# A change to a kernel

A Trainium2 kernel in raw Bass. Each change is traced through the code before it is run; then its result is given, and at the end why.

## The inputs

From the reference program:

~~~python
D_MODEL = 1024
BATCH = 1
SEQ = 512
DEPTH = 1
DEC_BATCH = 8
DEC_SEQ = 16
PAST_LEN = 512
CHUNK = 64
MIX_WIDTH = D_MODEL
HEAD_DIM = 64
ATT_WIDTH = D_MODEL // 2
ATT_HEADS = ATT_WIDTH // HEAD_DIM
CONV_CH = MIX_WIDTH - ATT_WIDTH
CONV_WIDTH = 31
IN_COLS = 3 * ATT_WIDTH + 2 * CONV_CH
Q_BLOCK = 128
PEER_HEADS = 8
PEER_KEY_DIM = 256
PEER_HALF = PEER_KEY_DIM // 2
N_KEYS = 128
N_EXPERTS = N_KEYS * N_KEYS
PEER_TOPK = 16
PEER_TOKEN_BLOCK = 256
EPS = 1e-6
kernel_name = "hybrid_stickbreak_conformer_peer_stream_step"
_drawn_inputs = setup_inputs
def setup_inputs(seed: int = 0) -> dict:
    key = jax.random.key(seed)
    ks = jax.random.split(key, 20)
    f32 = jnp.float32
    nrm = lambda k, shape, s: jax.random.normal(k, shape, f32) * s
    return {
        "x_prompt": nrm(ks[0], (BATCH, SEQ, D_MODEL), 1.0),
        "x_sample": nrm(ks[1], (DEC_BATCH, DEC_SEQ, D_MODEL), 1.0),
        "cache_k": nrm(ks[2], (DEPTH, DEC_BATCH, ATT_HEADS, PAST_LEN, HEAD_DIM), 1.0),
        "cache_v": nrm(ks[3], (DEPTH, DEC_BATCH, ATT_HEADS, PAST_LEN, HEAD_DIM), 1.0),
        "state_conv": nrm(ks[4], (DEPTH, DEC_BATCH, CONV_WIDTH - 1, CONV_CH), 0.5),
        "norm1_g": 1.0 + nrm(ks[5], (DEPTH, D_MODEL), 0.02),
        "w_in": nrm(ks[6], (DEPTH, D_MODEL, IN_COLS), D_MODEL ** -0.5),
        "q_norm_g": 1.0 + nrm(ks[7], (DEPTH, HEAD_DIM), 0.02),
        "k_norm_g": 1.0 + nrm(ks[8], (DEPTH, HEAD_DIM), 0.02),
        "conv_w": nrm(ks[9], (DEPTH, CONV_WIDTH, CONV_CH), CONV_WIDTH ** -0.5),
        "conv_b": nrm(ks[10], (DEPTH, CONV_CH), 0.01),
        "conv_ln_g": 1.0 + nrm(ks[11], (DEPTH, CONV_CH), 0.02),
        "conv_ln_b": nrm(ks[12], (DEPTH, CONV_CH), 0.01),
        "w_out": nrm(ks[13], (DEPTH, MIX_WIDTH, D_MODEL), MIX_WIDTH ** -0.5),
        "norm2_g": 1.0 + nrm(ks[14], (DEPTH, D_MODEL), 0.02),
        "peer_wq": nrm(ks[15], (DEPTH, D_MODEL, PEER_HEADS * PEER_KEY_DIM), D_MODEL ** -0.5),
        "peer_keys": nrm(ks[16], (DEPTH, 2, N_KEYS, PEER_HALF), PEER_HALF ** -0.5),
        "peer_u": nrm(ks[17], (DEPTH, N_EXPERTS, D_MODEL), D_MODEL ** -0.5),
        "peer_v": nrm(ks[18], (DEPTH, N_EXPERTS, D_MODEL), 0.5),
    }
def setup_inputs(seed=0):
    import zlib
    import numpy as np
    out = dict(_drawn_inputs(seed))
    spreads = {}
    factors = {'q_norm_g': 10.691,
     'k_norm_g': 8.655,
     'conv_b': 2.738,
     'conv_ln_b': 11.359,
     'conv_ln_g': 2.724,
     'norm2_g': 2.699}
    for name, (base, spread) in spreads.items():
        noise = np.random.default_rng([zlib.crc32(name.encode()), seed]).standard_normal(out[name].shape)
        drawn = base * np.exp(spread * noise) if base else spread * noise
        out[name] = __import__('jax').numpy.asarray(drawn.astype(out[name].dtype))
    for name, factor in factors.items():
        out[name] = (out[name] * factor).astype(out[name].dtype)
    return out
~~~

## The kernel

This version passes the check below. Parts that the changes do not touch are left out, as marked.

~~~python
from contextlib import ExitStack
import concourse.bass as bass
from concourse import mybir
F32 = mybir.dt.float32
BF16 = mybir.dt.bfloat16
U32 = mybir.dt.uint32
ALU = mybir.AluOpType
ACT = mybir.ActivationFunctionType
AX_X = mybir.AxisListType.X
P = 128
D = 1024
DC = D // P
SEQ = 512
DEC_B, DEC_T = 8, 16
PAST = 512
HEADS, HD = 8, 64
AW = HEADS * HD
CC = AW // P
# ... lines 19 to 22 left out
PH, PK = 8, 16
NKEY = 128
UNITS = 2 * PH
PICKS = PH * PK
GRP = 4
NGRP = PICKS // GRP
NEG = -3.0e38
MASKED = -1.0e30
NT = 1 + SEQ // P
PASSES = [[0, 1], [2, 3, 4]]
TMAX = max(len(t) for t in PASSES) * P
GATE, CONVA, KEY, VAL, QRY = 4, 3, 1, 2, 0
# ... lines 35 to 41 stand in the diff
    for p, tiles in enumerate(PASSES):
        n0 = p * WPP
        if p == 0:
            items += [("wload", 0), ("wload", 1)]
        items += [("norm", p, u) for u in tiles] + [("fence", "norm", p)]
        body = []
        for j, blk in enumerate(BLOCKS):
            body += [("proj", p, blk, u) for u in tiles]
            body.append(("wload", n0 + j + 2))
        body.append(("projend", p))
        body.append(("fence", "proj", p))
        for h in range(HEADS):
# ... lines 54 to 60 stand in the diff
        out, done = [], 0
        for i, it in enumerate(body):
            out.append(it)
            if i in slots:
                upto = -(-TAPS * (slots.index(i) + 1) // len(slots))
                out += taps[done:upto]
                done = upto
        items += out
        items += [("ln", p), ("fence", "att", p)]
        items += [("out", p, u) for u in tiles] + [("outend", p), ("fence", "out", p)]
        items += [("wload", n0 + 7), ("wload", n0 + 8)]
        for m in range(UNITS):
            items.append(("query", p, m))
            if m % 4 == 3:
                n = n0 + 7 + m // 4 + 2
                if n < 2 * WPP:
# ... lines 77 to 114 stand in the diff
    def nth(it):
        return kinds[it[0]].index(it) + 1
    projs = kinds["proj"]
    turned = [it for it in projs if it[2] in TURNED]
    xusers = [it for it in items if it[0] in ("norm", "out")]
    slot_in_pass = {u: (p, i) for p, tiles in enumerate(PASSES) for i, u in enumerate(tiles)}
    def count(of, upto, blocks):
        return sum(1 for it in of[:upto] if it[2] in blocks)
    ctx = ExitStack()
    with ctx:
        def sb(name, shape, dt=F32):
            return ctx.enter_context(nc.sbuf_tensor(name, shape, dt))
        def sem(name):
            return ctx.enter_context(nc.semaphore(name))
# ... lines 129 to 135 left out
        mixT = sb("mixT", [P, DC, TMAX])
# ... lines 137 to 157 left out
        rstd = sb("rstd", [P, 2, NT])
        rstd2 = sb("rstd2", [P, NT])
        hs8 = sb("hs8", [P, HEADS])
        idx = sb("idx", [P, NT * PICKS], U32)
        gates = sb("gates", [P, NT * PICKS])
        idx_u = sb("idx_u", [P, 2, GRP], U32)
        idx_v = sb("idx_v", [P, 2, GRP], U32)
        dots = sb("dots", [P, 2, GRP])
        gelu = sb("gelu", [P, 2, GRP])
        coef = sb("coef", [P, 2, GRP])
        small = sb("small", [P, 3 * PH])
        qT = q_or_top[:, :].rearrange("p (c t) -> p c t", c=CC)
        HALF_TOP = CC * TMAX // 2
        sv = q_or_top[:, 0:HALF_TOP].rearrange("p (t m k) -> p t m k", t=3, m=UNITS)
        si = q_or_top[:, HALF_TOP:2 * HALF_TOP].bitcast(U32).rearrange("p (t m k) -> p t m k", t=3, m=UNITS)
# ... lines 173 to 186 left out
        sig = work[:, 0:1536].rearrange("p (a d) -> p a d", a=3)
# ... lines 188 to 193 left out
        lnsq = work[:, 0:CC * TMAX].rearrange("p (c t) -> p c t", c=CC)
# ... lines 195 to 197 left out
        cand = work[:, 0:2048].rearrange("p (h c) -> p h c", h=PH)
        eq = work[:, 2048:4096].rearrange("p (j a) -> p j a", a=PK)
        hflat = hT[:, :, :].rearrange("p c t -> p (c t)")
        tv = hflat[:, 0:128].rearrange("p (h k) -> p h k", h=PH)
        tp = hflat[:, 128:256].bitcast(U32).rearrange("p (h k) -> p h k", h=PH)
        ta = hflat[:, 256:384].bitcast(U32)
        tb = hflat[:, 384:512].bitcast(U32)
        taf = hflat[:, 512:640]
        tbf = hflat[:, 640:768]
        sif = hflat[:, 768:1024].rearrange("p (m k) -> p m k", m=UNITS)
        i0 = hflat[:, 1024:1152]
        i1 = hflat[:, 1152:1280]
        te = hflat[:, 1280:1408].rearrange("p (h k) -> p h k", h=PH)
# ... lines 211 to 227 left out
        norm_sq = sem("norm_sq")
        norm_rstd = sem("norm_rstd")
        norm_tr = sem("norm_tr")
        norm_ev = sem("norm_ev")
# ... lines 232 to 237 stand in the diff
        turn_src = sem("turn_src")
        turn_mm = sem("turn_mm")
        turn_ev = sem("turn_ev")
        turn_out = [sem("turn_out0"), sem("turn_out1")]
# ... lines 242 to 256 left out
        ln_dve = sem("ln_dve")
        ln_act = sem("ln_act")
# ... lines 259 to 271 left out
        pick_shift = sem("pick_shift")
        pick_exp = sem("pick_exp")
        pick_done = sem("pick_done")
# ... lines 275 to 292 left out
        def last(kind, p, of=None):
# ... lines 294 to 296 left out
        for n, it in enumerate(turned):
# ... lines 298 to 304 left out
        def fence(eng, stage, p):
            if stage == "norm":
                eng.wait_ge(norm_ev, 2 * last("norm", p))
                eng.wait_ge(norm_rstd, 2 * last("norm", p))
            if stage == "proj":
                n = last("proj", p)
                nt = last(None, p, turned)
                eng.wait_ge(proj_read_act, count(projs, n, (GATE, KEY, VAL, QRY)))
                eng.wait_ge(proj_read_dve, count(projs, n, (CONVA,)))
                eng.wait_ge(turn_src, nt)
                eng.wait_ge(turn_ev, nt)
                eng.wait_ge(turn_mm, nt)
                for s in range(2):
                    mine = [outs_by_slot[i][0] for i in range(nt) if i % 2 == s]
                    if mine[-1]:
# ... lines 320 to 326 stand in the diff
                eng.wait_ge(out_h2, last("out", p))
                for n in (last("out", p) - 1, last("out", p)):
                    wait_stored(eng, x1_out, n)
                    wait_stored(eng, h2_out, n)
            if stage == "query":
                eng.wait_ge(top_done, last("query", p))
                eng.wait_ge(score_mm, last("query", p))
            if stage == "pick":
                eng.wait_ge(pick_done, last("pick", p))
                eng.wait_ge(pick_exp, last("pick", p))
        def wait_stored(eng, sems, n):
            eng.wait_ge(sems[(n - 1) % 2], 16 * ((n + 1) // 2))
        def wslot(n):
            return wbuf[:, n % 2, :, :]
        def wait_weights(eng, n):
            eng.wait_ge(w_in_slot[n % 2], 16 * (n // 2 + 1))
        def z_banks(p, h):
            return 3 * (h % 2)
        block = ctx.enter_context(nc.Block())
        @block.sync
        def _(sp):
            def load_params():
# ... lines 349 to 356 left out
                sp.dma_start(kg_bc[:, :], k_norm_g.to_broadcast([P, HD])).then_inc(params_in, 16)
            def load_late_params():
# ... lines 359 to 361 left out
                sp.dma_start(g2_bc[:, :], norm2_g.to_broadcast([P, D])).then_inc(hist_in, 16)
                sp.dma_start(conv_sample[0, :, 0:HIST - DEC_T, :],
                             state_conv[0, :, DEC_T:HIST, :]).then_inc(hist_in, 16)
            def load_x(it):
                m = xusers.index(it)
                u = it[2]
                if it[0] == "norm" and m >= 2 and xusers[m - 2][0] == "norm":
                    sp.wait_ge(norm_sq, nth(xusers[m - 2]))
                    sp.wait_ge(norm_tr, nth(xusers[m - 2]))
                if it[0] == "out" and m >= 2 and xusers[m - 2][0] == "out":
                    sp.wait_ge(out_h2, nth(xusers[m - 2]))
                    wait_stored(sp, x1_out, nth(xusers[m - 2]))
                sp.dma_start(xs[:, m % 2, :], tile_of(x_prompt, x_sample, u)).then_inc(x_in[m % 2], 16)
            def load_w(n):
                p, j = divmod(n, WPP)
                if n >= 2:
                    pp, jj = divmod(n - 2, WPP)
                    if jj < 5:
                        sp.wait_ge(proj_mm, pp * len(projs) * 0 + max(
# ... lines 381 to 393 left out
            def store_proj(it):
                _, p, blk, u = it
                if blk == VAL:
                    sp.wait_ge(proj_read_act, count(projs, nth(it), (GATE, KEY, VAL, QRY)))
                    if u == 0:
                        for b in range(DEC_B):
                            sp.dma_start(v_sample[0, b].rearrange("h t d -> t h d"),
                                         v_sb[DEC_T * b:DEC_T * b + DEC_T, 0, :].rearrange(
                                             "p (h d) -> p h d", h=HEADS)).then_inc(v_out, 16)
                    else:
                        sp.dma_start(v_prompt[0, 0, :, (u - 1) * P:u * P, :].rearrange("h t d -> t h d"),
                                     v_sb[:, u, :].rearrange("p (h d) -> p h d", h=HEADS)).then_inc(v_out, 16)
                if blk in TURNED:
# ... lines 407 to 411 left out
                    if blk == KEY and u == 0:
                        for b in range(DEC_B):
                            sp.dma_start(k_sample[0, b].rearrange("h t d -> t h d"),
                                         src[DEC_T * b:DEC_T * b + DEC_T, :].rearrange(
                                             "p (h d) -> p h d", h=HEADS)).then_inc(turn_out[n % 2], 16)
                    elif blk == KEY:
                        sp.dma_start(k_prompt[0, 0, :, (u - 1) * P:u * P, :].rearrange("h t d -> t h d"),
                                     src.rearrange("p (h d) -> p h d", h=HEADS)).then_inc(turn_out[n % 2], 16)
# ... lines 420 to 440 left out
            def store_out(it):
                n, u = nth(it), it[2]
                sp.wait_ge(out_add, n)
                sp.dma_start(x1_dram[u], xs[:, xusers.index(it) % 2, :]).then_inc(x1_out[(n - 1) % 2], 16)
                sp.wait_ge(out_h2, n)
                sp.dma_start(h2_dram[u], h2s[:, n % 2, :]).then_inc(h2_out[(n - 1) % 2], 16)
            def load_peer_rows(t):
# ... lines 448 to 450 left out
                else:
                    sp.wait_ge(kturn_mm, DEC_B * (HEADS // 2))
# ... lines 453 to 458 left out
            def store_y(t):
                sp.wait_ge(y_read, t + 1)
                sp.dma_start(tile_of(y_prompt, y_sample, t), tok_rows[:, 2 + t % 2, :]).then_inc(y_out[t % 2], 16)
            for i, it in enumerate(items):
# ... lines 463 to 479 left out
                elif kind == "kturn":
                    c, b = it[1:]
                    if b == DEC_B - 1:
                        if c + 1 < HEADS // 2:
                            load_cache(c + 1, "k")
                elif kind == "att" and it[1] == 0 and it[2] % 2 == 0 and it[2] >= 2:
                    c = it[2] // 2 + 1
                    if 2 <= c < HEADS // 2:
# ... lines 488 to 490 left out
                elif kind == "out":
                    if it[2] == PASSES[it[1]][0]:
                        load_x(it)
                        load_x(("out", it[1], PASSES[it[1]][1]))
                    elif it[2] != PASSES[it[1]][1]:
                        load_x(it)
# ... lines 497 to 505 stand in the diff
            sp.wait_ge(v_out, 16 * (DEC_B + NT - 1))
            for s in range(2):
                sp.wait_ge(turn_out[s], tot[s])
        @block.gpsimd
        def _(pool):
# ... lines 511 to 534 left out
            def gathers(g, half, n, tile_picked):
                for which, (stage, filled, free, landed, rows, table) in enumerate((
# ... lines 537 to 541 left out
                    nc.gpsimd.tensor_copy(stage[:, half, :], idx[:, bass.ds(n * GRP, GRP)]).then_inc(filled, 1)
                    pool.wait_ge(filled, n + 1)
                    nc.gpsimd.nop(nofuse=True)
                    for k in range(GRP):
# ... lines 546 to 548 left out
                        ).then_inc(landed[half], 16)
            picks = kinds["pick"]
            for t in range(NT):
                pool.wait_ge(pick_done, nth(("pick", slot_in_pass[t][0], t)))
# ... lines 553 to 560 left out
        def _(pe):
# ... lines 562 to 580 left out
            def norm(it):
# ... lines 582 to 590 left out
            def proj(it):
                _, p, blk, u = it
                n = nth(it)
                ts = slot_in_pass[u][1]
                wn = p * WPP + BLOCKS.index(blk)
                wait_weights(pe, wn)
                if n >= 5:
                    before = projs[n - 5]
                    if before[2] == CONVA:
                        pe.wait_ge(proj_read_dve, count(projs, n - 4, (CONVA,)))
                    else:
                        pe.wait_ge(proj_read_act, count(projs, n - 4, (GATE, KEY, VAL, QRY)))
# ... lines 603 to 616 left out
            def kturn(it):
                _, c, b = it
# ... lines 619 to 627 left out
            def scores(p, h):
                n = HEADS * p + h + 1
                zb = z_banks(p, h)
# ... lines 631 to 669 left out
            def weigh(p, h):
                n = HEADS * p + h + 1
                zb = z_banks(p, h)
# ... lines 673 to 685 left out
                else:
# ... lines 687 to 693 left out
                    for kb in range(4):
                        q0 = max(kb - 1, 0) * P
                        z = bank(zb + min(kb, 2))
                        base = (2 * P if kb == 3 else 0) - q0
                        for j in range(kb, 4):
                            qj = max(j - 1, 0) * P
# ... lines 700 to 705 stand in the diff
                orow = bank(zb)[lo:lo + HD, :]
                if p == 0:
                    pe.wait_ge(vc_in[c % 2], 16 * DEC_B * (c // 2 + 1))
                    pe.matmul(orow[:, 0:P], v_sb[:, 0, head], wts[:, KR * P:(KR + 1) * P], start=True, stop=False,
# ... lines 710 to 725 left out
            def ln(p):
# ... lines 727 to 733 left out
                pe.wait_ge(ln_act, 7 * p + 1)
# ... lines 735 to 738 left out
            def out_mms(it):
                _, p, u = it
                n, ts = nth(it), slot_in_pass[u][1]
# ... lines 742 to 760 left out
            def query(p, m):
# ... lines 762 to 780 left out
            def add_experts(half, n, closes=False, landed=None):
                pe.wait_ge(diag_done, n + 1)
                pe.wait_ge(v_in[half], landings(n) if landed is None else landed)
# ... lines 784 to 800 left out
            def add(t, g):
# ... lines 802 to 804 left out
            for i, it in enumerate(items):
# ... lines 806 to 810 left out
                elif kind == "fence":
                    fence(pe, it[1], it[2])
                    if it[1] == "norm" and it[2] == 0:
                        history()
                elif kind == "proj":
                    proj(it)
                    before = projs[nth(it) - 2] if nth(it) >= 2 else None
                    if before and before[1] == it[1] and before[2] in TURNED:
                        turn(before)
                elif kind == "projend":
                    turn(("proj", it[1], BLOCKS[-1], PASSES[it[1]][-1]))
                elif kind == "kturn":
                    kturn(it)
                elif kind == "att":
                    scores(it[1], it[2])
                    if it[2] >= 1:
# ... lines 827 to 832 stand in the diff
                    out_mms(it)
                    if it[2] != PASSES[it[1]][0]:
                        out_turn(kinds["out"][nth(it) - 2])
                elif kind == "outend":
                    out_turn(("out", it[1], PASSES[it[1]][-1]))
                elif kind == "query":
                    query(it[1], it[2])
# ... lines 840 to 843 left out
                elif kind == "add":
                    add(it[1], it[2])
# ... lines 846 to 851 left out
        def _(act):
# ... lines 853 to 861 left out
            def then(ins):
                steps[0] += 1
                ins.then_inc(act_step, 1)
                act.wait_ge(act_step, steps[0])
# ... lines 866 to 869 left out
            def norm(it):
# ... lines 871 to 877 left out
                rms(stat[:, 0:1], 1.0 / D, rstd[:, 0, u:u + 1]).then_inc(norm_rstd, 1)
                act.wait_ge(norm_rstd, 2 * n - 1)
                nc.scalar.mul(rstd[:, 1, u:u + 1], rstd[:, 0, u:u + 1], -1.0).then_inc(norm_rstd, 1)
            def proj(it):
                _, p, blk, u = it
                n, ts = nth(it), slot_in_pass[u][1]
                b = bank(n % 4)
                if blk == CONVA:
                    return
                act.wait_ge(proj_mm, n)
# ... lines 888 to 894 stand in the diff
                    r = count(projs, n, (KEY, QRY))
                    if r >= 3:
                        act.wait_ge(raw_used, r - 2)
                    nc.scalar.activation(raw[:, r % 2, :], b, ACT.Copy, scale=rstd[:, 0, u:u + 1]).then_inc(proj_read_act, 1)
                    act.wait_ge(head_ms, r)
                    rms(hs8[:, :], 1.0 / HD, hs8[:, :]).then_inc(head_rstd, 1)
            def turn_copy(it):
                _, p, blk, u = it
                n, ts = turned.index(it), slot_in_pass[u][1]
                act.wait_ge(turn_mm, n + 1)
                src = bank(4 + n % 2).rearrange("p (c t) -> p c t", c=CC)
                if blk == KEY:
                    ins = nc.scalar.copy(kT[:, :, u * P:(u + 1) * P], src)
                elif blk == QRY:
# ... lines 909 to 916 left out
            def weights(p, h):
# ... lines 918 to 927 left out
                nc.scalar.activation(w, z, ACT.Exp).then_inc(att_w, 1)
            def head_copy(p, h):
                n = HEADS * p + h + 1
                t = len(PASSES[p]) * P
                lo = HD * (h % 2)
                act.wait_ge(att_o, n)
                nc.scalar.copy(mixT[lo:lo + HD, h // 2, 0:t], bank(z_banks(p, h))[lo:lo + HD, 0:t]).then_inc(att_ev, 1)
            def softplus_tail(p, h):
                n = HEADS * p + h + 1
                if p == 0:
                    z, s = bank(z_banks(p, h), 2)[:, 0:(KR + 2) * P], soft[:, 0:(KR + 2) * P]
                else:
                    z = bank(z_banks(p, h), 3).rearrange("p (a t) -> p a t", a=3)[:, :, 0:TMAX]
# ... lines 941 to 944 left out
                use("exp ln")
                then(nc.scalar.activation(s, z, ACT.Abs))
                then(nc.scalar.activation(s, s, ACT.Exp, scale=-1.0))
# ... lines 948 to 966 stand in the diff
                act.wait_ge(out_add, n)
                first = it[2] == PASSES[it[1]][0]
                if n >= 3:
# ... lines 970 to 975 left out
            def out_copy(it):
                n, ts = nth(it), slot_in_pass[it[2]][1]
                act.wait_ge(out_tr, n)
                for j in range(2):
                    nc.scalar.copy(hT[:, 4 * j:4 * j + 4, ts * P:(ts + 1) * P],
# ... lines 981 to 988 left out
            def pick(it):
                n = nth(it)
                act.wait_ge(pick_shift, n)
                use("exp ln")
                nc.scalar.activation(te, te, ACT.Exp).then_inc(pick_exp, 1)
            def gelu_group(half, n):
# ... lines 995 to 997 left out
                nc.scalar.activation(gelu[:, half, :], dots[:, half, :], ACT.Gelu).then_inc(gelu_done, 1)
            def diag_group(half, n):
# ... lines 1000 to 1002 left out
                for k in range(GRP):
                    ins = nc.scalar.activation(diag[:, half, k, :], ident[:, :], ACT.Copy,
                                               scale=coef[:, half, k:k + 1])
                ins.then_inc(diag_done, 1)
            def y_copy(t):
                act.wait_ge(v_used, NGRP * (t + 1))
                act.wait_ge(seeded, t + 1)
                nc.scalar.copy(tok_rows[:, 2 + t % 2, :], y_ps).then_inc(y_read, 1)
# ... lines 1011 to 1019 stand in the diff
                elif kind == "norm":
                    norm(it)
                elif kind == "fence":
                    fence(act, it[1], it[2])
                    if it[1] == "norm" and it[2] == 0:
# ... lines 1025 to 1031 left out
                elif kind == "proj":
                    proj(it)
                    before = projs[nth(it) - 2] if nth(it) >= 2 else None
                    if before and before[1] == it[1] and before[2] in TURNED:
                        turn_copy(before)
                elif kind == "projend":
                    turn_copy(("proj", it[1], BLOCKS[-1], PASSES[it[1]][-1]))
                elif kind == "kturn":
                    c, b = it[1:]
                    if b % 2 == 0:
                        act.wait_ge(kturn_mm, nth(it))
                        if c >= 1 and b == 0:
                            act.wait_ge(att_z, 2 * c)
                        nc.scalar.copy(kTc[:, b, :, :].rearrange("p r k -> p (r k)"),
                                       bank(2)).then_inc(kturn_ev_act, 1)
                elif kind == "att":
# ... lines 1048 to 1058 stand in the diff
                    out(it)
                    if it[2] != PASSES[it[1]][0]:
                        out_copy(kinds["out"][nth(it) - 2])
                elif kind == "outend":
# ... lines 1063 to 1070 stand in the diff
                    diag_group(it[2] % 2, NGRP * it[1] + it[2])
                elif kind == "peerloop":
                    t = it[1]
                    use("gelu")
                    with act.Fori(NGRP // 2 * t + 1, NGRP // 2 * (t + 1) - 1) as i:
# ... lines 1076 to 1083 stand in the diff
            v = nc.vector
            def then(ins):
                steps[0] += 1
                ins.then_inc(dve_step, 1)
                dve.wait_ge(dve_step, steps[0])
            def setup():
                then(v.memset(eps_t[:, :], EPS))
                then(v.memset(neg_ones[:, :], -1.0))
                then(v.memset(mean_ones[:, :], 1.0 / AW))
                then(v.memset(convP[:, :, 0:HIST], 0.0))
                dve.wait_ge(setup_tr, 1)
                v.tensor_copy(par[:, 0:NPR - 1], bank(4)[:, 0:NPR - 1])
                v.tensor_scalar(par[:, NPR - 1:NPR], bank(4)[:, NPR - 1:NPR], float(HD) ** -0.5, None, ALU.mult)
# ... lines 1097 to 1100 left out
            def norm(it):
                n, u = nth(it), it[2]
                ts = slot_in_pass[u][1]
                dve.wait_ge(norm_tr, n)
                for j in range(2):
                    src = bank(2 * (n % 2) + j).rearrange("p (c t) -> p c t", c=4)
                    v.tensor_tensor(hT[:, 4 * j:4 * j + 4, ts * P:(ts + 1) * P], src,
                                    par[:, 4 * j:4 * j + 4].unsqueeze(2).to_broadcast([P, 4, P]),
                                    ALU.mult).then_inc(norm_ev, 1)
# ... lines 1110 to 1112 left out
                    if outs_by_slot[n - 2][0]:
                        dve.wait_ge(turn_out[n % 2], outs_by_slot[n - 2][0])
            def proj(it):
# ... lines 1116 to 1128 stand in the diff
                    dve.wait_ge(proj_read_dve, count(projs, n, (CONVA,)))
                    dve.nop().then_inc(turn_src, 1)
                elif blk in (KEY, QRY):
                    t = turned.index(it)
                    r = count(projs, n, (KEY, QRY))
                    dve.wait_ge(proj_read_act, count(projs, n, (GATE, KEY, VAL, QRY)))
                    src = raw[:, r % 2, :]
                    then(v.tensor_tensor(sqr, src, src, ALU.mult))
                    v.tensor_reduce(hs8[:, :], sqr.rearrange("p (h d) -> p h d", h=HEADS), AX_X,
                                    ALU.add).then_inc(head_ms, 1)
                    dve.wait_ge(head_rstd, r)
                    turn_slot_free(t)
                    dst = tsrc[:, t % 2, :].rearrange("p (h d) -> p h d", h=HEADS)
# ... lines 1142 to 1144 left out
                    if blk == KEY:
                        dve.wait_ge(raw_used, r)
                        v.tensor_tensor(dst, dst, kg_bc[:, :].unsqueeze(1).to_broadcast([P, HEADS, HD]),
                                        ALU.mult).then_inc(turn_src, 1)
# ... lines 1149 to 1151 left out
            def conv(p, w):
# ... lines 1153 to 1166 left out
                for i, (c, src, acc) in enumerate(parts):
                    if w:
                        dve.wait_ge(conv_step, base + len(parts) * (w - 1) + i + 1)
                        v.scalar_tensor_tensor(out=acc, in0=src, scalar=tapw[:, c, w:w + 1], in1=acc,
                                               op0=ALU.mult, op1=ALU.add).then_inc(conv_step, 1)
                    else:
                        v.tensor_scalar(acc, src, tapw[:, c, 0:1], par[:, DC + c:DC + c + 1], ALU.mult,
                                        ALU.add).then_inc(conv_step, 1)
            def att(p, h):
# ... lines 1176 to 1187 left out
                ins = v.scalar_tensor_tensor(out=l, in0=z, scalar=0.0, in1=s, op0=ALU.max, op1=ALU.add)
                if p == 0:
                    then(ins)
                    for r in range(KR - 2, -1, -1):
                        ins = v.tensor_tensor(lsum[:, r * P:(r + 1) * P], lsum[:, r * P:(r + 1) * P],
                                              lsum[:, (r + 1) * P:(r + 2) * P], ALU.add)
                        if r:
                            then(ins)
                ins.then_inc(att_l, 1)
            def ln(p):
                t = len(PASSES[p]) * P
                c4 = mixT[:, CC:2 * CC, 0:t]
# ... lines 1200 to 1215 stand in the diff
            def out(it):
                n, u, m = nth(it), it[2], xusers.index(it)
                dve.wait_ge(x_in[m % 2], 16 * (m // 2 + 1))
                dve.wait_ge(out_mm, n)
                v.tensor_tensor(xs[:, m % 2, :], xs[:, m % 2, :], bank(2 * (n % 2), 2), ALU.add).then_inc(out_add, 1)
                dve.wait_ge(out_rstd, n)
                v.scalar_tensor_tensor(out=h2s[:, n % 2, :], in0=xs[:, m % 2, :], scalar=rstd2[:, u:u + 1],
                                       in1=g2_bc[:, :], op0=ALU.mult, op1=ALU.mult).then_inc(out_h2, 1)
            def top16(p, m):
                nt = len(PASSES[p])
                dve.wait_ge(score_mm, UNITS * p + m + 1)
                sc = [bank(2 + m % 2)[:, i * P:(i + 1) * P] for i in range(nt)]
                for i in range(nt):
                    ins = v.max(sv[:, i, m, 0:8], sc[i])
                then(ins)
                for i in range(nt):
                    v.max_index(si[:, i, m, 0:8], sv[:, i, m, 0:8], sc[i])
                    ins = v.match_replace(rest[:, i, :], sv[:, i, m, 0:8], sc[i], NEG)
                then(ins)
                for i in range(nt):
                    ins = v.max(sv[:, i, m, 8:16], rest[:, i, :])
                then(ins)
# ... lines 1238 to 1288 stand in the diff
                    ins = v.tensor_tensor_reduce(u_rows[:, half, k, :], u_rows[:, half, k, :], tok_rows[:, t % 2, :],
                                                 1.0, 0.0, ALU.mult, ALU.add, dots[:, half, k:k + 1])
                ins.then_inc(dots_done, 1)
            def coef_group(half, n):
# ... lines 1293 to 1295 left out
                v.tensor_tensor(coef[:, half, :], gelu[:, half, :], gates[:, bass.ds(n * GRP, GRP)],
                                ALU.mult).then_inc(coef_done, 1)
            def dots_item(t, g):
                n = NGRP * t + g
                if g == 0:
                    dve.wait_ge(rows_in[t % 2], 32 * (t // 2 + 1))
# ... lines 1302 to 1308 stand in the diff
                elif kind == "norm":
                    norm(it)
                elif kind == "fence":
                    fence(dve, it[1], it[2])
                elif kind == "proj":
                    proj(it)
                elif kind == "kturn":
                    c, b = it[1:]
                    if b % 2 == 1:
                        dve.wait_ge(kturn_mm, nth(it))
# ... lines 1319 to 1323 left out
                elif kind == "att":
                    att(it[1], it[2])
                elif kind == "ln":
                    ln(it[1])
                elif kind == "out":
                    out(it)
                elif kind == "query":
                    if it[2] >= 1:
# ... lines 1332 to 1339 stand in the diff
                    coef_group(it[2] % 2, NGRP * it[1] + it[2])
                elif kind == "peerloop":
                    t = it[1]
                    with dve.Fori(NGRP // 2 * t + 1, NGRP // 2 * (t + 1) - 1) as i:
                        for half in range(2):
                            n = i * 2 + half
                            dve.wait_ge(gelu_done, n - 1)
                            dot_group(t, half, n, (i + 1) * (16 * GRP))
                            coef_group(half, n)
_INS = ["x_prompt", "x_sample", "cache_k", "cache_v", "state_conv", "norm1_g", "w_in", "q_norm_g", "k_norm_g",
        "conv_w", "conv_b", "conv_ln_g", "conv_ln_b", "w_out", "norm2_g", "peer_wq", "peer_keys", "peer_u", "peer_v"]
_OUTS = [(1, SEQ, D), (DEC_B, DEC_T, D), (1, 1, HEADS, SEQ, HD), (1, 1, HEADS, SEQ, HD), (1, 1, HIST, AW),
         (1, DEC_B, HEADS, DEC_T, HD), (1, DEC_B, HEADS, DEC_T, HD), (1, DEC_B, HIST, AW)]
def kernel(**inputs):
# ... lines 1354 to 1358 left out
    for name in _INS:
        a = _np.ascontiguousarray(inputs[name])
        arrays[f"in_{name}_dram"] = a
        args.append(nc.dram_tensor(f"in_{name}_dram", a.shape, F32, kind="ExternalInput").ap())
    for i, shape in enumerate(_OUTS):
        args.append(nc.dram_tensor(f"out_{i}_dram", shape, F32, kind="ExternalOutput").ap())
# ... lines 1365 to 1367 left out
~~~

## The check

Each version is built for the chip and then run in the instruction-level simulator with its race detector on. The run must end, and the outputs must be finite and agree with the reference within bounds. A version can fail by a data race, a semaphore race, a deadlock, NaN or inf, wrong values, a read of memory that it has not written, or a refusal by the build. The simulator fills memory that was never written with NaN and refuses most reads of bytes that still belong to an earlier tile.

## Change 1, to the kernel above

~~~diff
--- before.py
+++ after.py
@@ -35,7 +35,8 @@
 BLOCKS = (GATE, CONVA, KEY, VAL, QRY)
 TURNED = (CONVA, KEY, QRY)
 WPP = len(BLOCKS) + 2 + 4
-COST = {"norm": 6, "proj": 8, "att": 18, "ln": 20, "out": 20, "query": 9, "pick": 40}
+PICK_STEPS = 4
+COST = {"norm": 4, "proj": 7, "att": 4, "attsum": 4, "ln": 9, "out": 17, "query": 6.5, "pickstep": 7, "pick": 7}
 def plan():
     items = [("setup",)]
     peers = [(t, g) for t in (0, 1) for g in range(NGRP)]
@@ -54,7 +55,10 @@
             if p == 0 and h % 2 == 0:
                 body += [("kturn", h // 2, b) for b in range(DEC_B)]
             body.append(("att", p, h))
+            if h >= 1:
+                body.append(("attsum", p, h - 1))
         body.append(("attend", p))
+        body.append(("attsum", p, HEADS - 1))
         first = 2 * len(tiles) + 2 + 1
         taps = [("conv", p, w) for w in range(TAPS)]
         slots = [i for i in range(first, len(body)) if body[i][0] in ("proj", "att")]
@@ -77,38 +81,57 @@
                     items.append(("wload", n))
         items += [("queryend", p), ("fence", "query", p)]
         for u in tiles:
+            items += [("pickstep", p, u, k) for k in range(PICK_STEPS)]
             items.append(("pick", p, u))
             if u <= 1:
                 items.append(("peerload", u))
         items.append(("fence", "pick", p))
-    start = items.index(("norm", 1, PASSES[1][0]))
+    start = items.index(("pickstep", 0, 1, 0))
     costs = [COST.get(it[0], 0) for it in items[start:]]
     out, done, spent = items[:start], 0, 0
     for it, cost in zip(items[start:], costs):
         out.append(it)
         spent += cost
-        want = len(peers) * spent // sum(costs)
+        want = int(len(peers) * spent / sum(costs) + 1e-6)
         for n in range(done, want):
             if n:
-                out.append(("add",) + peers[n - 1])
+                t, g = peers[n - 1]
+                if g == 0 and t:
+                    out.append(("ycopy", t - 1))
+                out.append(("add", t, g))
             out.append(("dots",) + peers[n])
         done = want
     assert done == len(peers)
     out += [("peerload", 2), ("add",) + peers[-1]]
     for t in range(2, NT):
         for g in (0, 1):
-            out += [("dots", t, g), ("add", t, g)]
+            out.append(("dots", t, g))
+            if g == 0:
+                out.append(("ycopy", t - 1))
+            out.append(("add", t, g))
         if t + 1 < NT:
             out.append(("peerload", t + 1))
         out.append(("peerloop", t))
         for g in (NGRP - 2, NGRP - 1):
             out += [("dots", t, g), ("add", t, g)]
-    out.append(("peerend",))
+    out.append(("ycopy", NT - 1))
+    return out
+def expert_work_first(items):
+    out, held = [], None
+    for it in items:
+        if it[0] not in ("dots", "add", "ycopy"):
+            if held:
+                out.append(held)
+            held = it if it[0] in COST else None
+            if held:
+                continue
+        out.append(it)
     return out
 def trunk(nc, x_prompt, x_sample, cache_k, cache_v, state_conv, norm1_g, w_in, q_norm_g, k_norm_g,
           conv_w, conv_b, conv_ln_g, conv_ln_b, w_out, norm2_g, peer_wq, peer_keys, peer_u, peer_v,
           y_prompt, y_sample, k_prompt, v_prompt, conv_prompt, k_sample, v_sample, conv_sample):
     items = plan()
+    vector_items = expert_work_first(items)
     kinds = {}
     for it in items:
         kinds.setdefault(it[0], []).append(it)
@@ -232,6 +255,7 @@
         proj_mm = sem("proj_mm")
         proj_read_act = sem("proj_read_act")
         proj_read_dve = sem("proj_read_dve")
+        gate_made = sem("gate_made")
         raw_used = sem("raw_used")
         head_ms = sem("head_ms")
         head_rstd = sem("head_rstd")
@@ -320,7 +344,7 @@
                         eng.wait_ge(turn_out[s], mine[-1])
             if stage == "att":
                 eng.wait_ge(att_ev, last("att", p))
-                eng.wait_ge(ln_dve, 6 * (p + 1))
+                eng.wait_ge(ln_dve, 4 * (p + 1))
                 eng.wait_ge(ln_mm, 2 * (p + 1))
             if stage == "out":
                 eng.wait_ge(out_ev, 2 * last("out", p))
@@ -497,9 +521,8 @@
                     store_out(it)
                 elif kind == "peerload":
                     load_peer_rows(it[1])
-                elif kind == "dots" and it[1] >= 1 and it[2] == 0:
-                    store_y(it[1] - 1)
-            store_y(NT - 1)
+                elif kind == "ycopy":
+                    store_y(it[1])
             for n in (NT - 1, NT):
                 wait_stored(sp, y_out, n)
             sp.wait_ge(hist_in, 16 * 3)
@@ -700,6 +723,10 @@
                             ins = pe.matmul(z[:, base + qj:base + TMAX], (neg_from if j == kb else neg_ones)[:, :],
                                             part(j, qj), start=False, stop=(j == 3), skip_group_check=True)
                 ins.then_inc(att_c, 1)
+            def sum_values(p, h):
+                n = HEADS * p + h + 1
+                zb = z_banks(p, h)
+                c = h // 2
                 pe.wait_ge(att_w, n)
                 lo = HD * (h % 2)
                 head = slice(h * HD, (h + 1) * HD)
@@ -827,6 +854,8 @@
                         weigh(it[1], it[2] - 1)
                 elif kind == "attend":
                     weigh(it[1], HEADS - 1)
+                elif kind == "attsum":
+                    sum_values(it[1], it[2])
                 elif kind == "ln":
                     ln(it[1])
                 elif kind == "out":
@@ -888,7 +917,11 @@
                 if blk == GATE:
                     act.wait_ge(norm_rstd, 2 * last("norm", p))
                     use("exp ln")
-                    nc.scalar.activation(sig[:, ts, :], b, ACT.Exp, scale=rstd[:, 1, u:u + 1]).then_inc(proj_read_act, 1)
+                    s = sig[:, ts, :]
+                    nc.scalar.activation(s, b, ACT.Exp, scale=rstd[:, 1, u:u + 1]).then_inc(proj_read_act, 1)
+                    act.wait_ge(proj_read_act, count(projs, n, (GATE, KEY, VAL, QRY)))
+                    then(nc.scalar.activation(s, s, ACT.Ln, bias=1.0))
+                    nc.scalar.activation(s, s, ACT.Exp, scale=-1.0).then_inc(gate_made, 1)
                 elif blk == VAL:
                     nc.scalar.activation(v_sb[:, u, :], b, ACT.Copy, scale=rstd[:, 0, u:u + 1]).then_inc(proj_read_act, 1)
                 else:
@@ -948,19 +981,22 @@
                 nc.scalar.activation(s, s, ACT.Ln, bias=1.0).then_inc(att_log, 1)
             def ln(p):
                 t = len(PASSES[p]) * P
-                act.wait_ge(ln_dve, 6 * p + 1)
+                act.wait_ge(ln_dve, 4 * p + 1)
                 nc.scalar.activation(lnsq[:, :, 0:t], mixT[:, CC:2 * CC, 0:t], ACT.Square).then_inc(ln_act, 1)
                 act.wait_ge(ln_mm, 2 * p + 2)
                 use("exp ln")
                 then(nc.scalar.activation(lnr[:, 0:t], bank(2)[:, 0:t], ACT.Ln, bias=eps_t[:, 0:1]))
                 nc.scalar.activation(lnr[:, 0:t], lnr[:, 0:t], ACT.Exp, scale=-0.5).then_inc(ln_act, 1)
-                act.wait_ge(ln_dve, 6 * p + 2)
+                act.wait_ge(ln_dve, 4 * p + 2)
                 for c in range(CC):
                     nc.scalar.activation(mixT[:, CC + c, 0:t], mixT[:, CC + c, 0:t], ACT.Identity,
                                          scale=par[:, DC + CC + c:DC + CC + c + 1],
                                          bias=par[:, DC + 2 * CC + c:DC + 2 * CC + c + 1]).then_inc(ln_act, 1)
                 act.wait_ge(ln_act, 7 * p + 6)
-                nc.scalar.activation(lnsq[:, :, 0:t], mixT[:, CC:2 * CC, 0:t], ACT.Exp, scale=-1.0).then_inc(ln_act, 1)
+                e4 = lnsq[:, :, 0:t]
+                then(nc.scalar.activation(e4, mixT[:, CC:2 * CC, 0:t], ACT.Exp, scale=-1.0))
+                then(nc.scalar.activation(e4, e4, ACT.Ln, bias=1.0))
+                nc.scalar.activation(e4, e4, ACT.Exp, scale=-1.0).then_inc(ln_act, 1)
             def out(it):
                 n, u = nth(it), it[2]
                 m = xusers.index(it)
@@ -1011,9 +1047,7 @@
             def dots_item(t, g):
                 use("gelu")
                 gelu_group(g % 2, NGRP * t + g)
-                if g == 0 and t >= 1:
-                    y_copy(t - 1)
-            for i, it in enumerate(items):
+            for it in vector_items:
                 kind = it[0]
                 if kind == "setup":
                     use("exp ln")
@@ -1048,11 +1082,10 @@
                     if it[2] >= 1:
                         weights(it[1], it[2] - 1)
                     softplus_tail(it[1], it[2])
-                    if it[2] >= 1:
-                        head_copy(it[1], it[2] - 1)
                 elif kind == "attend":
                     weights(it[1], HEADS - 1)
-                    head_copy(it[1], HEADS - 1)
+                elif kind == "attsum":
+                    head_copy(it[1], it[2])
                 elif kind == "ln":
                     ln(it[1])
                 elif kind == "out":
@@ -1063,8 +1096,8 @@
                     out_copy(("out", it[1], PASSES[it[1]][-1]))
                 elif kind == "query":
                     query_copy(it[1], it[2])
-                elif kind == "pick":
-                    pick(it)
+                elif kind == "pickstep" and it[3] == 2:
+                    pick(("pick", it[1], it[2]))
                 elif kind == "dots":
                     dots_item(it[1], it[2])
                 elif kind == "add":
@@ -1076,8 +1109,8 @@
                         for half in range(2):
                             gelu_group(half, i * 2 + half)
                             diag_group(half, i * 2 + half)
-                elif kind == "peerend":
-                    y_copy(NT - 1)
+                elif kind == "ycopy":
+                    y_copy(it[1])
         @block.vector
         def _(dve):
             steps = [0]
@@ -1116,13 +1149,10 @@
                 _, p, blk, u = it
                 n, ts = nth(it), slot_in_pass[u][1]
                 b = bank(n % 4)
-                if blk == GATE:
-                    dve.wait_ge(proj_read_act, count(projs, n, (GATE, KEY, VAL, QRY)))
-                    then(v.tensor_scalar(sig[:, ts, :], sig[:, ts, :], 1.0, None, ALU.add))
-                    then(v.reciprocal(sig[:, ts, :], sig[:, ts, :]))
-                elif blk == CONVA:
+                if blk == CONVA:
                     t = turned.index(it)
                     dve.wait_ge(proj_mm, n)
+                    dve.wait_ge(gate_made, count(projs, n, (CONVA,)))
                     turn_slot_free(t)
                     v.scalar_tensor_tensor(out=tsrc[:, t % 2, :], in0=b, scalar=rstd[:, 0, u:u + 1],
                                            in1=sig[:, ts, :], op0=ALU.mult, op1=ALU.mult).then_inc(proj_read_dve, 1)
@@ -1200,16 +1230,12 @@
                 dve.wait_ge(ln_mm, 2 * p + 1)
                 v.tensor_tensor(c4, c4, bank(1)[:, 0:t].unsqueeze(1).to_broadcast([P, CC, t]),
                                 ALU.subtract).then_inc(ln_dve, 1)
-                dve.wait_ge(ln_dve, 6 * p + 1)
+                dve.wait_ge(ln_dve, 4 * p + 1)
                 dve.wait_ge(ln_act, 7 * p + 2)
                 v.tensor_tensor(c4, c4, lnr[:, 0:t].unsqueeze(1).to_broadcast([P, CC, t]),
                                 ALU.mult).then_inc(ln_dve, 1)
                 dve.wait_ge(ln_act, 7 * p + 7)
                 e4 = lnsq[:, :, 0:t]
-                v.tensor_scalar(e4, e4, 1.0, None, ALU.add).then_inc(ln_dve, 1)
-                dve.wait_ge(ln_dve, 6 * p + 3)
-                v.reciprocal(e4, e4).then_inc(ln_dve, 1)
-                dve.wait_ge(ln_dve, 6 * p + 4)
                 for j in range(2):
                     v.tensor_tensor(c4[:, 2 * j:2 * j + 2, :], c4[:, 2 * j:2 * j + 2, :], e4[:, 2 * j:2 * j + 2, :],
                                     ALU.mult).then_inc(ln_dve, 1)
@@ -1238,51 +1264,59 @@
                 for i in range(nt):
                     ins = v.max_index(si[:, i, m, 8:16], sv[:, i, m, 8:16], rest[:, i, :])
                 ins.then_inc(top_done, 1)
-            def pick(it):
-                _, p, u = it
-                n, ts = nth(it), slot_in_pass[u][1]
-                s_ts = sv[:, ts, :, :].rearrange("p (h c) k -> p h c k", c=2)
-                then(v.tensor_tensor(cand.rearrange("p h (a b) -> p h a b", a=PK),
-                                     s_ts[:, :, 0, :].unsqueeze(3).to_broadcast([P, PH, PK, PK]),
-                                     s_ts[:, :, 1, :].unsqueeze(2).to_broadcast([P, PH, PK, PK]), ALU.add))
-                for h in range(PH):
-                    ins = v.max(tv[:, h, 0:8], cand[:, h, :])
-                then(ins)
-                for h in range(PH):
-                    ins = v.max_index(tp[:, h, 0:8], tv[:, h, 0:8], cand[:, h, :])
-                then(ins)
-                for h in range(PH):
-                    ins = v.match_replace(cand[:, h, :], tv[:, h, 0:8], cand[:, h, :], NEG)
-                then(ins)
-                for h in range(PH):
-                    ins = v.max(tv[:, h, 8:16], cand[:, h, :])
-                then(ins)
-                for h in range(PH):
-                    v.max_index(tp[:, h, 8:16], tv[:, h, 8:16], cand[:, h, :])
-                v.tensor_tensor(te, tv, tv[:, :, 0:1].to_broadcast([P, PH, PK]), ALU.subtract).then_inc(pick_shift, 1)
-                dve.wait_ge(pick_shift, n)
-                tpf = tp.rearrange("p h k -> p (h k)")
-                v.tensor_scalar(ta, tpf, 4, None, ALU.logical_shift_right)
-                v.tensor_scalar(tb, tpf, PK - 1, None, ALU.bitwise_and)
-                then(v.tensor_copy(sif.rearrange("p m k -> p (m k)"), si[:, ts, :, :].rearrange("p m k -> p (m k)")))
-                v.tensor_copy(taf, ta)
-                then(v.tensor_copy(tbf, tb))
+            def pick(p, u, step):
+                n, ts = nth(("pick", p, u)), slot_in_pass[u][1]
                 sif4 = sif.rearrange("p (h c) k -> p h c k", c=2)
-                for half, (place, key) in enumerate(((taf, i0), (tbf, i1))):
+                e4 = eq.rearrange("p (h j) a -> p h j a", h=PH)
+                def key_of(place, half, key):
                     then(v.tensor_tensor(eq, place.unsqueeze(2).to_broadcast([P, PICKS, PK]),
                                          iota16[:, :].unsqueeze(1).to_broadcast([P, PICKS, PK]), ALU.is_equal))
-                    e4 = eq.rearrange("p (h j) a -> p h j a", h=PH)
                     then(v.tensor_tensor(e4, e4, sif4[:, :, half, :].unsqueeze(2).to_broadcast([P, PH, PK, PK]),
                                          ALU.mult))
                     then(v.tensor_reduce(key, eq, AX_X, ALU.add))
-                then(v.scalar_tensor_tensor(out=idx[:, u * PICKS:(u + 1) * PICKS], in0=i0, scalar=float(NKEY),
-                                            in1=i1, op0=ALU.mult, op1=ALU.add))
-                dve.wait_ge(pick_exp, n)
-                then(v.tensor_reduce(small[:, 0:PH], te, AX_X, ALU.add))
-                then(v.reciprocal(small[:, PH:2 * PH], small[:, 0:PH]))
-                v.tensor_tensor(gates[:, u * PICKS:(u + 1) * PICKS].rearrange("p (h k) -> p h k", h=PH), te,
-                                small[:, PH:2 * PH].unsqueeze(2).to_broadcast([P, PH, PK]),
-                                ALU.mult).then_inc(pick_done, 1)
+                if step == 0:
+                    s_ts = sv[:, ts, :, :].rearrange("p (h c) k -> p h c k", c=2)
+                    then(v.tensor_tensor(cand.rearrange("p h (a b) -> p h a b", a=PK),
+                                         s_ts[:, :, 0, :].unsqueeze(3).to_broadcast([P, PH, PK, PK]),
+                                         s_ts[:, :, 1, :].unsqueeze(2).to_broadcast([P, PH, PK, PK]), ALU.add))
+                    for h in range(PH):
+                        ins = v.max(tv[:, h, 0:8], cand[:, h, :])
+                    then(ins)
+                elif step == 1:
+                    for h in range(PH):
+                        ins = v.max_index(tp[:, h, 0:8], tv[:, h, 0:8], cand[:, h, :])
+                    then(ins)
+                    for h in range(PH):
+                        ins = v.match_replace(cand[:, h, :], tv[:, h, 0:8], cand[:, h, :], NEG)
+                    then(ins)
+                elif step == 2:
+                    for h in range(PH):
+                        ins = v.max(tv[:, h, 8:16], cand[:, h, :])
+                    then(ins)
+                    for h in range(PH):
+                        v.max_index(tp[:, h, 8:16], tv[:, h, 8:16], cand[:, h, :])
+                    v.tensor_tensor(te, tv, tv[:, :, 0:1].to_broadcast([P, PH, PK]),
+                                    ALU.subtract).then_inc(pick_shift, 1)
+                elif step == 3:
+                    dve.wait_ge(pick_shift, n)
+                    tpf = tp.rearrange("p h k -> p (h k)")
+                    v.tensor_scalar(ta, tpf, 4, None, ALU.logical_shift_right)
+                    v.tensor_scalar(tb, tpf, PK - 1, None, ALU.bitwise_and)
+                    then(v.tensor_copy(sif.rearrange("p m k -> p (m k)"),
+                                       si[:, ts, :, :].rearrange("p m k -> p (m k)")))
+                    v.tensor_copy(taf, ta)
+                    then(v.tensor_copy(tbf, tb))
+                    key_of(taf, 0, i0)
+                else:
+                    key_of(tbf, 1, i1)
+                    then(v.scalar_tensor_tensor(out=idx[:, u * PICKS:(u + 1) * PICKS], in0=i0, scalar=float(NKEY),
+                                                in1=i1, op0=ALU.mult, op1=ALU.add))
+                    dve.wait_ge(pick_exp, n)
+                    then(v.tensor_reduce(small[:, 0:PH], te, AX_X, ALU.add))
+                    then(v.reciprocal(small[:, PH:2 * PH], small[:, 0:PH]))
+                    v.tensor_tensor(gates[:, u * PICKS:(u + 1) * PICKS].rearrange("p (h k) -> p h k", h=PH), te,
+                                    small[:, PH:2 * PH].unsqueeze(2).to_broadcast([P, PH, PK]),
+                                    ALU.mult).then_inc(pick_done, 1)
             def dot_group(t, half, n, landed):
                 dve.wait_ge(u_in[half], landed)
                 for k in range(GRP):
@@ -1302,7 +1336,7 @@
                 if n >= 2:
                     dve.wait_ge(gelu_done, n - 1)
                 dot_group(t, g % 2, n, (n // 2 + 1) * 16 * GRP)
-            for i, it in enumerate(items):
+            for it in vector_items:
                 kind = it[0]
                 if kind == "setup":
                     setup()
@@ -1332,8 +1366,10 @@
                         top16(it[1], it[2] - 1)
                 elif kind == "queryend":
                     top16(it[1], UNITS - 1)
+                elif kind == "pickstep":
+                    pick(*it[1:])
                 elif kind == "pick":
-                    pick(it)
+                    pick(it[1], it[2], PICK_STEPS)
                 elif kind == "dots":
                     dots_item(it[1], it[2])
                 elif kind == "add":
~~~

### Trace

1. The hunks, in order.
 - `COST`/`PICK_STEPS`: new weights, with new kinds `attsum` and `pickstep`.
 - `plan()`: `attsum` after each `att` with `h >= 1` and after `attend`; four `pickstep` items before `pick`; interleaving starts at `("pickstep", 0, 1, 0)`; `ycopy` items replace the `y_copy` inside `dots` and `peerend`.
 - `expert_work_first`: new item order, used by ACT and DVE only.
 - Semaphore `gate_made`; `ln_dve` counts go from 6 to 4 per pass.
 - SP: `store_y` at `ycopy`.
 - PE: `weigh` split into `weigh` and `sum_values` (z banks, `wts`, `att_o`).
 - ACT: gate sigmoid and ln sigmoid finished by Ln and Exp; `head_copy` moves to `attsum`; the pick Exp runs at step 2.
 - DVE: gate and ln add/reciprocal removed; `pick` cut into five steps.

2. Plan arithmetic. From the start item the costs are: tile 1 pick 4*7+7 = 35, norm 12, proj 15*7 = 105, att 32, attsum 32, ln 9, out 51, query 16*6.5 = 104, three picks 105. The sum is 485. All partial sums are exact halves, so `int(64*spent/485 + 1e-6)` ends at 64 and `assert done == len(peers)` holds. Items with no cost attract no expert work, because `want` does not move.

3. Does `expert_work_first` lose an item? `held` is appended when the next non-expert item arrives. The last costed item is followed by a fence and then `peerload`, both outside `COST`, so it is flushed. For a costed X, PE has X, experts(X); ACT and DVE have experts(X), X. X-1 is emitted before experts(X) on every engine.

4. Can that inversion deadlock? It does if PE's X needs ACT or DVE work of X while experts(X) on ACT or DVE need a PE `add` of experts(X). With two buffers per half, `diag(a+2)` needs PE `add(a)`, so a group of three adds behind one X has that need; one or two adds do not. A `ycopy` needs `v_used` at `NGRP * (t + 1)`, the preceding tile's last add.

5. Group sizes: one unit of cost is 0.132 groups. Costs 4 to 7 give at most one. `ln` runs from 216 to 225, so `want` goes from 28 to 29: one group. This matters, since PE's `ln` waits `ln_act, 7 * p + 1`, made by ACT's own ln. Its experts are add 27 and dots 28; diag 27 needs add 25, issued on PE before ln. No cycle there.

6. The outs run to 242, 259 and 276, with `want` 31, 34 and 36. The second, u=3, carries three: add 30, dots 31, add 31, dots 32, `ycopy 0`, add 32, dots 33. ACT's ycopy needs PE add 31, which follows PE's out(u=3). Does PE's out(u=3) need ACT or DVE work of u=3? It is `out_mms(u=3)`, then `out_turn(u=2)`. The printed consumers use bank `2 * (n % 2)`, so n=4 reuses n=2's, finished in pass 0; `out_turn(u=2)` takes `out_h2` for u=2, and DVE and ACT run out(u=2) before experts(u=3). The waits inside `out_mms` and `out_turn` are left out. On the printed structure PE reaches add 30 and add 31 alone, so the suspicion closes.

7. Other PE items. `proj(X)` waits reads four projections back and turns X-1. `att h` runs `scores(h)` and `weigh(h-1)`, fed by `att_l` of h-1. `attsum(h-1)` waits `att_w` from ACT's `att h`, emitted before experts(attsum). `query` is partly left out; it carries at most one group, so its experts need only earlier adds.

8. Split of `weigh`. PE order is still scores(h), weigh(h-1), sum_values(h-1), scores(h+1). ACT order is still weights(h-1), softplus_tail(h), head_copy(h-1). `attend` runs weigh(7) and `attsum 7` follows at once, before `ln`. The next `weights(h)` consumes `att_c` for h, issued after sum_values(h-1); the Trainium skill's TensorE page states that MATMULs start and complete in program order, so `wts` is not overwritten early. `n`, `zb` and `c` are defined again in the new function; the tail at lines 710 to 725 is left out, so its other names cannot be checked.

9. Gate. ACT runs Exp into `sig`, waits its own `proj_read_act`, runs Ln under `then`, then Exp with `gate_made`. The bank is released at the first Exp, its only PSUM reader here. DVE's CONVA waits `gate_made` at `count(projs, n, (CONVA,))`: pass 0 tiles wait 1 and 2, pass 1 tiles 3, 4 and 5. GATE goes through the same tiles in the same order, so value k means the k-th gate is finished. The proj fence omits `gate_made`, but `proj_read_dve` implies it, since every gate has a CONVA reader.

10. ln. `ln_dve` increments are subtract 1, multiply 2, and two final multiplies 3 and 4. Waits `4 * p + 1`, `4 * p + 2` and the fence's `4 * (p + 1)` match. `ln_act` stays at seven: Square, rstd, four Identity, last Exp; the two middle steps use `act_step` through `then`. DVE takes `e4` after `7 * p + 7`. `lnsq` is overwritten only after `ln_mm, 2 * p + 2`, when PE has read it. Values: Ln(1+e) then Exp(-1) gives 1/(1+e); the norm scale near 2.7 keeps exp(-z) far below overflow. Exp and Ln share one table set.

11. Pick steps. Same operations, same order, same `then` calls. DVE step 2 increments `pick_shift`, ACT's `pickstep` with k=2 does the Exp, step 3 does not touch `te`, and the closing step waits `pick_exp`. Experts(step 2) precede step 2 on both engines, so neither waits on the other's later item. Temporaries kept from one step to the next are in `hflat` and `work`. Do the experts, now live between steps, write there? Their printed outputs are `dots`, `gelu`, `coef`, `diag`, `u_rows` and `tok_rows`. The first three are separate tensors; where the others live is left out, but pass 1 already ran experts beside norm, attention and picks, which use `hT` and `work`. In step 2 the unwaited `max_index` writes to `tp` are followed by the subtract, waited in step 3 through `pick_shift`.

12. Starting before pass 0 ends: dots 0 needs tile 0's `pick_done` and `peerload 0`, both before the start item. Tile 1 is needed from n=32, far behind `pick 0 1`.

13. `ycopy` in SP: `store_y(0)` waits `y_read` 1, made on ACT before its out(u=3). Nothing on that path needs a later SP item, as u=3's x is loaded with the first out. In the tail the order is dots(t,0), ycopy t-1, add(t,0), so add(t,0) still follows the evacuation, and the last `ycopy` replaces `peerend`. SP stores all five tiles before `wait_stored`.

14. Pool: v gather 32 needs PE add 30, and dots 33 comes after that gather; by step 6 PE reaches add 30 without DVE's out(u=3).

15. Weighing. No fault follows from the printed lines. The riskiest place is the three-group set behind out(u=3), where ACT waits in `ycopy 0` for PE work placed after that same out; DVE's and ACT's out(u=2) stand ahead of it, which lets PE through. What remains is in unprinted waits. The forecast is a pass.

Verdict before the run: it passes the check (chance of passing: 85 in 100).

### Result

The version passed the check.

## Why change 1 passed

A near version deadlocked:

~~~text
DeadlockException: Deadlock detected!
simulate(): machine quiescent with 5 timeline(s) still parked — deadlock:
  Core 0: ACT waits for DVE, DVE waits for ACT.
  The program has branches, so an instruction said to be still to come may never run.
  Core 0: ACT is stuck at I-5271 (EventSemaphore, just before kernel.py:1033): dots_done (Sem176) is 66 and must be >= 95. DVE I-8649 (ISA, kernel.py:1322) would add 1, but comes 8 instructions after I-8091, where DVE is stuck; 15 more instructions would add to it.
[cut]
~~~

From that version to this one:

~~~diff
--- before.py
+++ after.py
@@ -120,11 +120,12 @@
     out, held = [], None
     for it in items:
-        if it[0] in ("dots", "add", "ycopy"):
-            out.append(it)
-        else:
+        if it[0] not in ("dots", "add", "ycopy"):
             if held:
                 out.append(held)
-            held = it
-    return out + [held] if held else out
+            held = it if it[0] in COST else None
+            if held:
+                continue
+        out.append(it)
+    return out
 def trunk(nc, x_prompt, x_sample, cache_k, cache_v, state_conv, norm1_g, w_in, q_norm_g, k_norm_g,
           conv_w, conv_b, conv_ln_g, conv_ln_b, w_out, norm2_g, peer_wq, peer_keys, peer_u, peer_v,
~~~

The change could most easily have broken in the reordering for ACT and DVE. `expert_work_first` puts the expert items that follow a work item in front of it. That is wrong for `peerloop`, which itself produces groups that later `dots` need. The line that keeps it right is `held = it if it[0] in COST else None`, with `continue`: `peerloop` is not in `COST`, so it is emitted in place.

The near version held every non-expert item. After `("peerloop", 2)` come `dots` and `add` for g = 30 and 31, so these overtook the loop. With NGRP = 32 the loop covers n = 66 to 93, and g = 30 of tile 2 is n = 94.

The message fits exactly: `dots_done` is 66, the groups 0 to 65, and ACT needs 95, the group 94. The 28 groups between belong to the overtaken loop. DVE's own wait is not named; likely it is `dve.wait_ge(gelu_done, n - 1)` in `dots_item`, asking 93, which ACT's skipped loop should have fed.

The deciding rule comes from the code, confirmed by the message: an item that makes a semaphore's earlier counts must stay ahead, on its engine, of items that wait for later ones.

The trace in hindsight. The forecast was right. No step's conclusion is false, but step 4's "two buffers per half" is a slip: the printed `diag[:, half, k, :]` has one buffer per half, two in all, which is what its rule that diag(a+2) needs add(a) rests on.

Step 3 came closest: it noted that the closing fence and `peerload` are outside `COST`, but only to show that the last costed item is flushed. It never tested `peerloop` against the `dots` after it, where the near version broke. Step 15 ranked the three-group set behind out(u=3) first; its numbers recount correctly (sum 485; `want` 31, 34, 36). The pass settles for this run the doubts in steps 6, 7, 8, 11 and 14, which rested on left-out waits, buffer views, the tail of `sum_values` or the unprinted Pool waits. It says nothing about the chip.

To carry over. When a change moves items ahead of others on some engines only, test every item kind that can be overtaken, loops included, for semaphore counts that the overtaking items wait for.
